# A change to a kernel

A Trainium2 kernel in raw Bass. Each change is traced through the code before it is run; then its result is given, and at the end why.

## The inputs

From the reference program:

~~~python
D_MODEL = 1024
BATCH = 1
SEQ = 512
DEPTH = 1
HEAD_DIM = 64
ATTN_PAIRS = ((128, 1), (512, 4), (2048, 16))
ATTN_GROUPS = 3
ATTN_HEADS_PER_GROUP = 8
ATTN_BLOCK = 64
ROPE_THETA = 10000.0
RET_HEADS = 8
RET_QK_DIM = 64
RET_V_DIM = 128
RET_CHUNK = 128
MOE_GROUPS = 8
MOE_EXPERTS_PER_GROUP = 8
MOE_N_EXPERTS = MOE_GROUPS * MOE_EXPERTS_PER_GROUP
MOE_TOP_K = 2
MOE_HIDDEN = 512
MOE_BLOCK = 128
NORM_EPS = 1e-6
ATTN_W = ATTN_GROUPS * ATTN_HEADS_PER_GROUP * HEAD_DIM
ATTN_OUT_W = ATTN_HEADS_PER_GROUP * HEAD_DIM
RET_QK_W = RET_HEADS * RET_QK_DIM
RET_V_W = RET_HEADS * RET_V_DIM
IN_SPLIT_POINTS = (ATTN_W, 2 * ATTN_W, 3 * ATTN_W,
                   3 * ATTN_W + RET_QK_W, 3 * ATTN_W + 2 * RET_QK_W,
                   3 * ATTN_W + 2 * RET_QK_W + RET_V_W,
                   3 * ATTN_W + 2 * RET_QK_W + 2 * RET_V_W)
IN_W = IN_SPLIT_POINTS[-1] + 2 * D_MODEL
DEPTH_2 = 2
D_MIX = D_MODEL
MLA_HEADS = 4
MLA_NOPE = 128
MLA_ROPE = 64
MLA_V = 128
def setup_inputs(seed=0):
    out = dict(first_inputs(seed))
    for name, value in second_inputs(seed + 1).items():
        if name != "x":
            out[name + "_2"] = value
    return out
def setup_inputs(seed=0):
    import zlib
    import numpy as np
    out = dict(_drawn_inputs(seed))
    spreads = {}
    factors = {'b_branch_gate': 5.31,
     'ret_gn_w': 2.783,
     'moe_b_group': 6.992,
     'moe_b_expert': 3.96,
     'norm_final_w': 2.682,
     'g_qn_2': 8.0,
     'g_kvn_2': 8.0,
     's_pool_2': 8.0,
     'b_mconv_2': 8.0,
     'b_i_2': 64.0,
     'g_mh_2': 8.0,
     'b_fconv_2': 8.0}
    for name, (base, spread) in spreads.items():
        noise = np.random.default_rng([zlib.crc32(name.encode()), seed]).standard_normal(out[name].shape)
        drawn = base * np.exp(spread * noise) if base else spread * noise
        out[name] = __import__('jax').numpy.asarray(drawn.astype(out[name].dtype))
    for name, factor in factors.items():
        out[name] = (out[name] * factor).astype(out[name].dtype)
    return out
~~~

## The kernel

This version passes the check below. Parts that the changes do not touch are left out, as marked.

~~~python
import numpy as np
import concourse.bass as bass
from concourse import mybir
from contextlib import ExitStack
f32 = mybir.dt.float32
i32 = mybir.dt.int32
ALU = mybir.AluOpType
ACT = mybir.ActivationFunctionType
AX = mybir.AxisListType
P = 128
S = 512
T = S // P
D = 1024
KT = D // P
EPS = 1e-6
NEG = -1.0e30
AG, AH, HD = 3, 8, 64
# ... lines 18 to 20 left out
RH, RK, RV = 8, 64, 128
WB = 2 * S - P
WOFF = S - P
CW = 384
class Tick:
# ... lines 26 to 31 left out
    def wait(self, n):
        self.eng.wait_ge(self.sem, n)
# ... lines 34 to 68 left out
    at, out = 0, {}
# ... lines 70 to 89 left out
RET_UNITS = [u for u in UORDER if u[0] == "ret"]
# ... lines 91 to 127 left out
class Space:
    def __init__(self, arena, at=0):
        self.arena, self.at = arena, at
    def __call__(self, *shape):
        n = int(np.prod(shape))
        v = self.arena[:, self.at:self.at + n]
        self.at += n
        assert self.at <= ARENA, self.at
        if len(shape) == 2:
            v = v.rearrange("p (a b) -> p a b", a=shape[0])
        if len(shape) == 3:
            v = v.rearrange("p (a b c) -> p a b c", a=shape[0], b=shape[1])
        return v
# ... lines 141 to 144 left out
    m.arena = arena
    sp = Space(arena)
    m.h = sp(T, D)
    m.aT = sp(KT, S)
# ... lines 149 to 155 left out
    sp = Space(arena, m.free)
    at = sp.at
# ... lines 158 to 163 left out
    m.gnw, m.gate_b, m.half = sp(D), sp(16), sp(1)
    m.ring_at = sp.at
    m.ring = [sp(KT, CW) for _ in range(NSLOT)]
    at = sp.at
# ... lines 168 to 188 left out
    at = sp.at
# ... lines 190 to 233 left out
    return sum(n for _, n, _ in MLOADS[c])
def load_chunk(sp, A, m, G, c):
    n = load_width(c)
    at = KT * P * sum(load_width(i) for i in range(c))
    src = A["w_in"][at:at + KT * P * n].rearrange("(p k n) -> p k n", p=P, k=KT)
    sp.dma_start(m.ring[c % NSLOT][:, :, 0:n], src).then_inc(G[f"w_in{c % NSLOT}"], 16)
def steps_of_chunk(c):
    return [s for s in range(NPROJ) if chunk_no(s) == c]
def first_of_mixer(sp, A, m, G):
    consts = A["consts"]
    cols, _ = const_columns()
# ... lines 245 to 250 left out
    sp.dma_start(m.tabs.rearrange("p a b -> p (a b)"),
                 consts[:, cols["fwd"][0]:cols["fwd"][0] + 3 * WB]).then_inc(G["tables_in"], 16)
# ... lines 253 to 257 left out
    need = Need(sp)
# ... lines 259 to 291 left out
def pe_mixer(nc, pe, m, G, banks):
    need = Need(pe)
    for s in range(NSTEP):
        if s < NPROJ:
# ... lines 296 to 300 left out
            for k in range(KT):
# ... lines 302 to 304 left out
                else:
                    rows = m.aT[:, k, t::4] if kind == "A" and b else m.aT[:, k, tile(t)]
# ... lines 307 to 317 left out
        if u and u[0] == "att":
# ... lines 319 to 323 left out
            for i, (h, g, t, bank, col, ks) in enumerate(ATT_PARTS[part]):
                rows = slice(HD * h, HD * h + HD)
# ... lines 326 to 329 left out
        if u and u[0] == "ret":
            _, hp, k, _ = u
            r, rows = RET_UNITS.index(u), slice(RK * k, RK * k + RK)
# ... lines 333 to 373 left out
def act_mixer(nc, act, A, m, G, banks):
    need = Need(act)
    step = Tick(act, G["act_step"])
    for s in range(NSTEP):
# ... lines 378 to 403 left out
        if s - 1 in ROPES:
# ... lines 405 to 407 left out
            src = banks[2][:, 0:2 * P].rearrange("p (i c) -> p i c", i=2)
            if kind == "A":
                need(G["s_done"], 2 * ATT_BANKS * (a - 1))
                dst = m.qk[a % 2][:, b, :, tile(t)]
            else:
                need(G["rs_done"], 8 * (a - 1))
                dst = m.rqk[a % 2][:, :, tile(t)]
            act.activation(dst, src, ACT.Copy).then_inc(G["qk_ready"], 1)
# ... lines 416 to 437 left out
        if u and u[0] == "att":
# ... lines 439 to 441 left out
            for hs, g, ts, bank, col in ATT_OUT[part]:
                n = HD * len(hs) * len(ts)
                src = banks[bank][:, col:col + n].rearrange("p (t h d) -> p t h d", t=len(ts), h=len(hs))
# ... lines 445 to 459 left out
def dve_mixer(nc, dve, m, G, banks):
    need = Need(dve)
# ... lines 462 to 464 left out
    neg, z, r, r2, s, lo = (m.ls[:, i, :] for i in range(6))
    step.wait(step(dve.tensor_scalar(neg, x, -1.0, None, ALU.mult)))
# ... lines 467 to 469 left out
    step.wait(step(dve.tensor_scalar(r2, z, 2.0, None, ALU.add)))
    step.wait(step(dve.reciprocal(r2, r2)))
    step.wait(step(dve.tensor_tensor(r, z, r2, ALU.mult)))
    step.wait(step(dve.tensor_tensor(r2, r, r, ALU.mult)))
    step.wait(step(dve.tensor_scalar(s, r2, 1.0 / 19, 1.0 / 17, ALU.mult, ALU.add)))
    for k in (15, 13, 11, 9, 7, 5, 3, 1):
        step.wait(step(dve.tensor_tensor(s, s, r2, ALU.mult)))
        step.wait(step(dve.tensor_scalar(s, s, 1.0 / k, None, ALU.add)))
    step.wait(step(dve.tensor_tensor(s, s, r, ALU.mult)))
    dve.scalar_tensor_tensor(m.lg.rearrange("p a b -> p (a b)"), s, -2.0, lo, ALU.mult, ALU.add)\
       .then_inc(G["lg_ready"], 1)
    for sn in range(NSTEP):
# ... lines 482 to 497 left out
        if u and u[0] == "att":
# ... lines 499 to 516 left out
            step.wait(step.n)
# ... lines 518 to 524 left out
        if u and u[0] == "ret":
# ... lines 526 to 529 left out
            for kt in range(T):
                need(G["rs_done"], 4 * r + kt + 1)
                c0 = WOFF - kt * P
# ... lines 533 to 536 left out
        if u and u[0] == "ret":
# ... lines 538 to 541 left out
            step.wait(k)
# ... lines 543 to 549 left out
            step.wait(step.n)
# ... lines 551 to 563 left out
def dve_mix_weights(dve, step, need, m, G, q):
# ... lines 565 to 567 left out
    step.wait(step(dve.tensor_tensor(m.top, tops[0], tops[1], ALU.max)))
    step.wait(step(dve.tensor_tensor(m.top, m.top, tops[2], ALU.max)))
    for g in range(AG):
        ins = dve.tensor_tensor(m.dif[:, g, :].rearrange("p (t h) -> p t h", t=T), tops[g], m.top, ALU.subtract)
# ... lines 572 to 574 left out
def dve_mix(dve, step, need, m, G, q):
# ... lines 576 to 582 left out
    step.wait(n)
    step.wait(step(dve.tensor_tensor(m.sden, m.wden[:, 0, :], m.wden[:, 1, :], ALU.add)))
    step.wait(step(dve.tensor_tensor(m.sden, m.sden, m.wden[:, 2, :], ALU.add)))
    step.wait(step(dve.reciprocal(m.sden, m.sden)))
    step.wait(step(dve.tensor_tensor(m.wden, m.dif, m.sden.unsqueeze(1).broadcast_to([P, AG, T * 2]), ALU.mult)))
# ... lines 588 to 592 left out
    step.wait(n)
    step.wait(step(dve.tensor_tensor(parts[0], parts[0], parts[1], ALU.add)))
    dve.tensor_tensor(y, parts[0], parts[2], ALU.add).then_inc(G["y_done"], 1)
def pool_mixer(nc, pool, A, m, G, y_slots):
    need = Need(pool)
# ... lines 598 to 600 left out
    pool.dma_start(y_slots[MAIN * CAP:, :].rearrange("(p a) (h n) -> p (a h) n", p=P, h=2),
                   zero.unsqueeze(1).broadcast_to([P, MORE * CAP // P * 2, 512])).then_inc(G["y_zeroed"], 16)
    step = Tick(pool, G["pool_step"])
    pool.memset(m.half, -0.5).then_inc(G["pool_step"], 1)
    step.n += 1
    for s in range(NSTEP):
# ... lines 607 to 614 left out
        if u and u[0] == "ret":
# ... lines 616 to 618 left out
            step.wait(step(pool.tensor_tensor(m.dt[r % 2], m.e12[:, 0, :], m.e12[:, 1, :], ALU.mult)))
# ... lines 620 to 622 left out
        if u and u[0] == "ret":
            r, (_, hp, k, _) = RET_UNITS.index(u), u
            need(G["var_ready"], r + 1)
            step.wait(step(pool.tensor_scalar(m.rstd, m.bmv[:, :, 1], EPS, None, ALU.add)))
# ... lines 627 to 632 left out
            step.wait(step(pool.tensor_tensor(m.rn2, m.rn, m.rg[hp % 2][:, :, tile(k)], ALU.mult)))
            w = m.gnw[:, tile(r)].unsqueeze(1).broadcast_to([P, T, RV])
            pool.tensor_tensor(m.y_ret[:, :, tile(r)], m.rn2, w, ALU.mult).then_inc(G["ry_ready"], 1)
def mixer_block(nc, m, G, banks, A, y_slots, by_token):
    with nc.Block() as block:
        @block.sync
        def _(sp):
            consts = A["consts"]
            cols, _ = const_columns()
            def table(dst, name, sem):
                a, n = cols[name]
                sp.dma_start(dst, consts[:, a:a + n]).then_inc(G[sem], 16)
# ... lines 645 to 667 left out
    sp = Space(m.arena, at)
# ... lines 669 to 677 left out
    for _ in range(n):
# ... lines 679 to 683 left out
def norm_block(nc, m, G, banks, v, kind, dst, w, b=None, eps=EPS, nln=0, runs=False, further=None, first=None, weight_in=False):
# ... lines 685 to 787 left out
    at = m.rqk_at
# ... lines 789 to 793 left out
def merge_block(nc, m, G, banks, A):
    merge_memory(m)
    with nc.Block() as block:
# ... lines 797 to 816 left out
        def _(pe):
            for i in range(3 * T):
# ... lines 819 to 821 left out
                src = m.y_att[:, t, :] if k == 0 else m.y_ret[:, t, 512 * (k - 1):512 * k]
# ... lines 823 to 875 left out
CAP = 32
# ... lines 877 to 889 left out
    sp = Space(arena, m.free)
# ... lines 891 to 895 left out
    m.before, m.ones = sp(P), sp(P)
# ... lines 897 to 909 left out
    m.G = sp(T, P)
# ... lines 911 to 915 left out
    at = sp.at
# ... lines 917 to 937 left out
def loads_of_router(sp, m, G, A):
    cols, _ = const_columns()
    consts = A["consts"]
    def load(dst, src):
        sp.dma_start(dst, src, allow_slow_non_contiguous=True).then_inc(G["rw_in"], 16)
# ... lines 943 to 946 left out
    for dst, name in ((m.iota, "iota"), (m.before, "before"), (m.ones, "ones"), (m.piota, "piota")):
        load(dst, consts[:, cols[name][0]:cols[name][0] + cols[name][1]])
    for at in range(WSLOT):
# ... lines 950 to 952 left out
def sp_moe(sp, m, G, A, eb_dram):
    def loads(i, n):
        for x in range(n):
            pp, j = x // 6, x % 6
            sp.wait_ge(G["up_done" if j < 4 else "down_done"], 4 * i + pp + 1)
# ... lines 958 to 967 left out
    with sp.If(n > 0):
        sp.wait_ge(G["up_done"], NE // 2)
# ... lines 970 to 976 left out
def pe_moe(pe, m, G, banks):
# ... lines 978 to 991 left out
        ins = pe.matmul(banks[7][:, 0:NE], m.ones, m.both[:, u, :], start=(u == 0), stop=(u == T - 1))
# ... lines 993 to 1001 left out
    def pair(i, pp, last):
# ... lines 1003 to 1014 left out
        ins.then_inc(G["up_done"], 1)
# ... lines 1016 to 1074 left out
def act_moe(act, m, G, banks, y_slots):
# ... lines 1076 to 1089 left out
    def experts(i, last):
        for pp in range(4):
            h, pr = pp // 2, pp % 2
            act.wait_ge(G["up_done"], 4 * i + pp + 1)
# ... lines 1094 to 1097 left out
            act.activation(m.ht, turned[:, :, 0:2 * CAP], ACT.Copy).then_inc(G["ht_ready"], 1)
            act.wait_ge(G["yo_ready"], 4 * i + pp + 3)
            rows = y_slots[bass.ds(8 * CAP * i + 2 * CAP * pp, 2 * CAP), :]
# ... lines 1101 to 1131 left out
def dve_moe(dve, m, G, banks):
    step = Tick(dve, G["r_step"])
    def do(ins):
        step.wait(step(ins))
    def over(x, n):
        return x.unsqueeze(2).broadcast_to([P, T, n])
    def first(x, top, oh, idx, tmp):
        do(dve.tensor_reduce(top, x, AX.X, ALU.max))
        do(dve.tensor_tensor(tmp, x, over(top, 8), ALU.is_equal))
        i8 = m.iota[:, 0:8].unsqueeze(1).broadcast_to([P, T, 8])
# ... lines 1142 to 1148 left out
        ins = dve.tensor_tensor(m.lg[:, t, :], banks[t][:, 0:NG + NE], m.rb, ALU.add)
        step(ins)
    step.wait(T)
# ... lines 1152 to 1154 left out
    step(dve.tensor_tensor(m.r8[0], gl, over(gmax, 8), ALU.subtract))
    step.wait(step.n)
# ... lines 1157 to 1159 left out
    do(dve.tensor_tensor(pr, el, m.r8[2].unsqueeze(3).broadcast_to([P, T, NG, GE]), ALU.mult))
# ... lines 1161 to 1166 left out
    do(dve.tensor_tensor(m.r1[2], m2, m1, ALU.subtract))
    dve.sem_inc(G["r_exp_in"], 1)
    eid = m.k8[0]
    for k, i in enumerate((i1, i2)):
        do(dve.scalar_tensor_tensor(eid[:, k, :], gidx, float(GE), i, ALU.mult, ALU.add))
        i64 = m.iota[:, 0:NE].unsqueeze(1).broadcast_to([P, T, NE])
        do(dve.tensor_tensor(m.pick[k], i64, over(eid[:, k, :], NE), ALU.is_equal))
    step(dve.tensor_tensor(m.both, m.pick[0], m.pick[1], ALU.add))
    step.wait(step.n)
# ... lines 1176 to 1192 left out
    def picks(width, n0):
        io = m.iota[:, 0:width].unsqueeze(1).broadcast_to([P, T, width])
        for k, g in enumerate((m.G1, m.G)):
            dve.tensor_tensor(g[:, :, 0:width], io,
                              m.yrel[:, k, :].unsqueeze(2).broadcast_to([P, T, width]),
# ... lines 1198 to 1209 left out
    do(dve.tensor_tensor(m.e64[3], m.e64[2], m.e64[1], ALU.subtract))
    for k in range(2):
        do(dve.tensor_tensor(prod, m.pick[k], m.e64[3].unsqueeze(1).broadcast_to([P, T, NE]), ALU.mult))
# ... lines 1213 to 1218 left out
    do(dve.scalar_tensor_tensor(ost, ost, float(MAIN - 1), eid, ALU.add, ALU.subtract))
# ... lines 1220 to 1289 left out
QL, KL, RP = 384, 256, 64
# ... lines 1291 to 1293 left out
DFF = 2816
NJ = DFF // P
# ... lines 1296 to 1299 left out
LSLOT = 3
NLN = 1 + 2 * L2
SLOT = KT * 512
NBLK = T * (T + 1) // 2
def layer_memory(arena):
# ... lines 1305 to 1310 stand in the diff
    m.nw, m.nb = sp(D), sp(D)
    m.lncol = sp(NLN, 2 * KT)
    m.nst, m.nmv = sp(T, 12), sp(T, 2)
    m.nss, m.nve, m.nrs, m.nmr, m.nrms = (sp(T) for _ in range(5))
    m.nhalf2 = sp(1)
    m.raw_at = at = sp.at
    m.raw = sp(T, RAW)
    n = Space(arena, at)
    m.ssb, m.pt = n(NBLK * P), n(NBLK * P)
    at = sp.at
    m.so = sp(T, XH * XD)
    m.fw = Space(arena, at)(D)
    m.trig_at = sp.at
    m.cos, m.sin, m.nsin = (sp(T, HD // 2) for _ in range(3))
    m.trig = Space(arena, m.trig_at)(3 * T * HD // 2)
# ... lines 1326 to 1331 left out
    m.wf = sp(NJ, 4)
# ... lines 1333 to 1339 left out
    at = sp.at
    m.yg = [Space(arena, at + D * i)(D) for i in range(2 * T)]
    m.lT = sp(6, S)
    m.sdx = [Space(arena, at + 1280 * i)(1280) for i in range(2)]
    m.kra, m.krb, m.krr = sp(T, 2, 32), sp(T, 2, 32), sp(T, 2 * RP)
    at = sp.at
    m.xp = Space(arena, at)(T, 256)
# ... lines 1347 to 1353 left out
    at = sp.at
    m.xq = sp(2, 3 + S)
    m.cv = sp(2, S)
    m.hm = Space(arena, at)(T * XH, XD)
    m.hmt = Space(arena, at)(T, XH * XD)
# ... lines 1359 to 1363 left out
    at = sp.at
    m.yp = Space(arena, at)(2, S)
    m.wt = sp(NBLK * P)
    m.ssq, m.rs2, m.rs1 = sp(2, T), sp(2, T), sp(2, T)
    m.mixT = m.aT
    f = Space(arena, m.ff_at)
    m.hidT = f(NJ, S)
    m.ff_gp = f.at
# ... lines 1372 to 1381 stand in the diff
    "l_small": 16 * 9, "lw_in0": 16 * 3, "lw_in1": 16 * 4, "lw_in2": 16 * 2, "l_proj": 34,
    "l_read": 30, "l_pre": 3, "l_latent_rs": 2, "l_latent": 2, "l_kr": 1, "l_turn": 8, "l_turned": 8,
    "l_rope": 4, "l_rot": 4, "l_qturn": 4, "l_qT": 4, "l_gate": 2, "l_gexp": 2, "l_logf": 1,
    "l_cum": 1, "l_a": 1, "l_arow": 1, "l_cm": 1, "l_cmT": 1, "l_pool": 2, "l_poolr": 2, "l_pw": 2,
    "l_pmix": 2, "l_conv": 2, "l_cT": 2, "l_mqk": 4, "l_mqkr": 4, "l_s": 16, "l_negm": 4,
# ... lines 1387 to 1394 stand in the diff
           "n_h", "n_out"]
class At:
    def __init__(self, G, eng, layer):
        self.G, self.eng, self.layer, self.seen = G, eng, layer, {}
    def __call__(self, name, n):
# ... lines 1400 to 1405 left out
        self.eng, self.G, self.seen = eng, G, {}
# ... lines 1407 to 1410 left out
class Own:
# ... lines 1412 to 1417 left out
    def wait(self, n):
        self.eng.wait_ge(self.sem, n)
    def do(self, ins):
        self.wait(self(ins))
# ... lines 1422 to 1436 left out
def log_sigmoid(own, dve, x, tmps, out, exp_in, exp_wait):
    neg, z, r, r2, s, lo = tmps
    own.do(dve.tensor_scalar(neg, x, -1.0, None, ALU.mult))
    own(dve.tensor_scalar(lo, x, 0.0, None, ALU.min))
# ... lines 1441 to 1451 left out
    return dve.scalar_tensor_tensor(out, s, -2.0, lo, ALU.mult, ALU.add)
# ... lines 1453 to 1466 left out
def slot_view(m, i):
    return m.slots[i].rearrange("p (k n) -> p k n", k=KT)
# ... lines 1469 to 1474 left out
def ffn_slot(l, c):
    a, b, s = mixer_slots(l)
    return (s, a, b)[c % 3]
FIRST = ([(t, i) for t in range(T) for i in range(2)],
         [(0, 0), (1, 0), (0, 1), (1, 1), (2, 0), (2, 1), (3, 0), (3, 1)])
def head_rows(h):
    return slice(64 * (h % 2), 64 * (h % 2) + 64)
def ln_rows(sp, m, G, A, v):
# ... lines 1483 to 1485 left out
    if v:
        sp.wait_ge(G["n_h"], T * v)
# ... lines 1488 to 1492 left out
def pe_ln_turn(pe, m, G, banks, ln, v, t):
    ln("n_z", T * v + t + 1)
    for half in range(2):
        for j in range(4):
            ins = pe.transpose(row_banks(banks, v, t)[half][:, tile(j)], m.z[:, t, tile(4 * half + j)], m.ident)
        ins.then_inc(G["n_turn"], 1)
def pe_ln_ready(ln, v, t):
    ln("n_a0", T * v + t + 1)
    ln("n_a1", T * v + t + 1)
# ... lines 1502 to 1505 left out
def act_ln_turned(act, m, G, banks, ln, v, t):
    ln("n_col", 16)
    ln("n_turn", 2 * (T * v + t) + 1)
    for k in range(4):
        ins = act.activation(m.aT[:, k, tile(t)], row_banks(banks, v, t)[0][:, tile(k)], ACT.Identity,
                             scale=m.lncol[:, v, k:k + 1], bias=m.lncol[:, v, KT + k:KT + k + 1])
    ins.then_inc(G["n_a0"], 1)
def dve_ln_turned(dve, m, G, banks, ln, v, t):
    ln("n_col", 16)
    ln("n_turn", 2 * (T * v + t) + 2)
    for k in range(4, KT):
        ins = dve.tensor_scalar(m.aT[:, k, tile(t)], row_banks(banks, v, t)[1][:, tile(k - 4)], m.lncol[:, v, k:k + 1],
                                m.lncol[:, v, KT + k:KT + k + 1], ALU.mult, ALU.add)
    ins.then_inc(G["n_a1"], 1)
def dve_ln_moments(dve, own, m, G, t, ready):
    for i in range(2):
        if ready[i]:
            own.wait(ready[i])
        n = own(dve.bn_stats(m.nst[:, t, 6 * i:6 * i + 6], m.h[:, t, 512 * i:512 * i + 512]))
    own.wait(n)
    own.do(dve.bn_aggr(m.nmv[:, t, :], m.nst[:, t, :]))
    dve.tensor_scalar(m.nve[:, t:t + 1], m.nmv[:, t, 1:2], LN_EPS, None, ALU.add).then_inc(G["n_var"], 1)
def dve_ln_added(dve, own, m, G, banks, ln, need, name, v, t):
    ln("n_h", T * v)
    ready = []
    for half in range(2):
        need(name, 2 * t + half + 1)
        x = m.h[:, t, 512 * half:512 * half + 512]
        ready.append(own(dve.scalar_tensor_tensor(x, x, ALPHA, row_banks(banks, v, t)[half][:, :], ALU.mult, ALU.add)))
# ... lines 1535 to 1542 left out
def pool_ln_rows(pool, own, m, G, ln, v):
    ln("n_w", 32 * (v + 1))
    for t in range(T):
        ln("n_z", T * v + t + 1)
        own.do(pool.tensor_tensor(m.h[:, t, :], m.z[:, t, :], m.nw, ALU.mult))
        pool.tensor_tensor(m.h[:, t, :], m.h[:, t, :], m.nb, ALU.add).then_inc(G["n_h"], 1)
def sp_tables(sp, m, G, A):
    cols, _ = const_columns()
    at, n = {}, 0
    for k, x in later_constants().items():
        at[k] = slice(n, n + x.shape[1])
        n += x.shape[1]
    c2, c = A["consts2"], cols["cos"][0]
    for dst, src in ((m.trig, A["consts"][:, c:c + 3 * T * HD // 2]), (m.causal, c2[:, at["causal"]]),
# ... lines 1557 to 1560 left out
        sp.dma_start(dst, src).then_inc(G["later_in"], 16)
def sp_layer_mixer(sp, need, before, m, G, A, l):
    a, b, c = mixer_slots(l)
    w = A["w_in_2"][l].rearrange("(k p) n -> p k n", p=P)
    def load(name, dst, src):
        sp.dma_start(dst, src, allow_slow_non_contiguous=True).then_inc(G[name], 16)
    if l:
        before(*done(6, 1))
    load("lw_in0", slot_view(m, a)[:, :, 0:QL], w[:, :, 0:QL])
    if l:
        before(*done(6, 3))
    load("lw_in1", slot_view(m, b)[:, :, 0:KL + RP], w[:, :, QL:C_XP])
    load("lw_in1", slot_view(m, b)[:, :, KL + RP:KL + RP + 8], w[:, :, C_IF:C_IF + 8])
# ... lines 1574 to 1584 left out
    for dst, name in ((m.wp, "w_pool_2"), (m.wmq, "w_mq_2"), (m.wmk, "w_mk_2")):
# ... lines 1586 to 1599 left out
def pe_layer_mixer(pe, need, ln, m, G, banks, l):
# ... lines 1601 to 1637 left out
    def turn(x):
        t, part = x // 2, x % 2
# ... lines 1640 to 1643 left out
        for j in range(3):
            src = m.krr[:, t, :] if part and j == 2 else m.raw[:, t, tile(3 * part + j)]
# ... lines 1646 to 1667 left out
        ins = pe.transpose(banks[5][0:XH, tile(t)], m.g[9][:, t, :], m.ident)
# ... lines 1669 to 1671 left out
    for pr in range(2):
        need("l_read", 12)
        for gg in range(2):
            g, rows = 2 * pr + gg, slice(64 * gg, 64 * gg + 64)
# ... lines 1676 to 1688 left out
    for pr in range(2):
        need("l_poolr", pr + 1)
        for gg in range(2):
            rows = slice(64 * gg, 64 * gg + 64)
# ... lines 1693 to 1697 left out
        ins = pe.transpose(banks[4][:, 16 + XH * t:16 + XH * t + XH], m.cm[0:XH, tile(t)],
                           m.ident[0:XH, 0:XH])
# ... lines 1700 to 1711 left out
    for y in range(4):
# ... lines 1713 to 1715 left out
        for hh in range(2):
            rows = slice(64 * hh, 64 * hh + 64)
# ... lines 1718 to 1782 left out
        for half, i in enumerate((a, b)):
# ... lines 1784 to 1806 left out
def act_layer_mixer(act, need, ln, m, G, banks, l):
    for n in range(18):
# ... lines 1809 to 1821 left out
        if n < 8:
            t, i = FIRST[l > 0][n]
            c0, width, lat = ((0, QL, QL), (QL, 328, KL))[i]
# ... lines 1825 to 1828 left out
        elif n < 12:
            act.activation(m.xp[:, n - 8, :], bank[:, 0:256], ACT.Copy).then_inc(G["l_read"], 1)
        elif n < 14:
            act.activation(m.xq[:, n - 12, 3:], bank[:, :], ACT.Copy).then_inc(G["l_read"], 1)
# ... lines 1833 to 1837 left out
    for pr in range(2):
        need("l_pool", pr + 1)
        act.activation(m.yp[:, pr, :], banks[6 + pr][:, :], ACT.Copy).then_inc(G["l_poolr"], 1)
# ... lines 1841 to 1848 left out
    for n in range(22, 26):
        need("l_proj", n + 1)
        act.activation(m.vt[:, n - 22, :], banks[n % 2][:, :], ACT.Copy).then_inc(G["l_read"], 1)
# ... lines 1852 to 1862 left out
    for n in range(26, 34):
        need("l_proj", n + 1)
        dst = m.knT[:, n - 26, :] if n < 30 else m.qnT[:, n - 30, :]
        act.activation(dst, banks[n % 2][:, :], ACT.Copy).then_inc(G["l_read"], 1)
    need("l_gate", 2)
    act.activation(m.g[11], m.g[10], ACT.Exp, scale=-1.0).then_inc(G["l_gexp"], 1)
    for h in range(MH + 1):
# ... lines 1870 to 1877 left out
        if h:
            need("l_pv", h)
            act.activation(m.mixT[:, h - 1, :], banks[3][:, :], ACT.Copy).then_inc(G["l_pvr"], 1)
        if h < MH:
            for i, (b, c, n) in enumerate(((1, 4, 4), (2, 8, 2), (3, 0, 4))):
                need("l_pt", 3 * h + i + 1)
                need("l_pv", h)
                act.activation(m.pt[:, P * c:P * (c + n)], banks[b][:, 0:P * n], ACT.Copy).then_inc(G["l_ptr"], 1)
    for pr, b in ((0, 1), (1, 2)):
        need("l_ret", pr + 1)
        act.activation(m.mixT[:, 6 + pr, :], banks[b][:, :], ACT.Copy).then_inc(G["l_retr"], 1)
def pool_layer_mixer(pool, need, before, own, m, G, l):
# ... lines 1890 to 1894 left out
    for i, width in enumerate((QL, KL)):
        need("l_read", 7 + i)
        own.do(pool.tensor_scalar(m.rs1[:, i, :], m.ssq[:, i, :], 1.0 / width, EPS, ALU.mult, ALU.add))
        pool.tensor_tensor(m.rs2[:, i, :], m.rs1[:, i, :], m.nhalf2.broadcast_to([P, T]), ALU.pow)\
# ... lines 1899 to 1901 left out
    pool.tensor_tensor(m.so, m.so, m.gmh.unsqueeze(1).broadcast_to([P, T, XH * XD]), ALU.mult)\
# ... lines 1903 to 1909 left out
    for h in range(MH):
        need("l_var", h + 1)
        pool.tensor_tensor(m.lrs, m.lve, m.nhalf2.broadcast_to([P, T]), ALU.pow).then_inc(G["l_rs"], 1)
def dve_layer_mixer(dve, need, own, m, G, banks):
# ... lines 1914 to 1916 left out
    for i, (c0, width) in enumerate(((0, QL), (QL, KL))):
        need("l_latent_rs", i + 1)
        x = m.raw[:, :, c0:c0 + width]
        dve.tensor_tensor(x, x, m.rs2[:, i, :].unsqueeze(2).broadcast_to([P, T, width]), ALU.mult)\
           .then_inc(G["l_latent"], 1)
    x = m.raw[:, :, QL + KL:QL + KL + RP].rearrange("p t (two d) -> p t two d", two=2)
    own(dve.tensor_tensor(m.kra, x, m.cos.unsqueeze(2).broadcast_to([P, T, 2, 32]), ALU.mult))
# ... lines 1924 to 1929 left out
    own(dve.tensor_tensor(gi, m.raw[:, :, 704:708], m.gb[:, 0:4].unsqueeze(1).broadcast_to([P, T, 4]), ALU.add))
    own.do(dve.tensor_tensor(x, m.raw[:, :, 708:712], m.gb[:, 4:8].unsqueeze(1).broadcast_to([P, T, 4]), ALU.add))
    log_sigmoid(own, dve, x, m.g[0:6], m.g[7], lambda ins: ins.then_inc(G["l_gate"], 1),
                lambda: need("l_gexp", 1)).then_inc(G["l_logf"], 1)
    def turned(x):
        t, part = x // 2, x % 2
        need("l_turn", x + 1)
        dve.tensor_tensor(m.lT[:, 3 * part:3 * part + 3, tile(t)],
                          banks[2 + part][:, 0:3 * P].rearrange("p (a c) -> p a c", a=3),
                          m.gain6[:, 3 * part:3 * part + 3].unsqueeze(2).broadcast_to([P, 3, P]),
# ... lines 1940 to 1959 left out
    dve.tensor_tensor(a, gi, b, ALU.subtract).then_inc(G["l_a"], 1)
# ... lines 1961 to 1967 left out
    for t in range(T):
# ... lines 1969 to 1972 left out
        cos = m.cos[:, t, :].unsqueeze(1).unsqueeze(1).broadcast_to([P, 4, 2, 32])
        sin = m.sin[:, t, :].unsqueeze(1).broadcast_to([P, 4, 32])
        nsin = m.nsin[:, t, :].unsqueeze(1).broadcast_to([P, 4, 32])
# ... lines 1976 to 1983 left out
    def head_moments(h):
        for t in range(T):
            n = own(dve.bn_stats(m.lst[:, t, :], m.hm[:, XH * t + h, :]))
        own.wait(n)
        for t in range(T):
            n = own(dve.bn_aggr(m.lmv[:, t, :], m.lst[:, t, :]))
        own.wait(n)
        dve.tensor_scalar(m.lve, m.lmv[:, :, 1], LN_EPS, None, ALU.add).then_inc(G["l_var"], 1)
    def head_normed(h):
        need("l_sg", 1)
        need("l_rs", h + 1)
        for t in range(T):
            x = m.hm[:, XH * t + h, :]
            n = own(dve.tensor_scalar(x, x, m.lmv[:, t, 0:1], m.lrs[:, t:t + 1], ALU.subtract, ALU.mult))
        own.wait(n)
        x = g4(m.hm)[:, :, h, :]
        dve.tensor_tensor(x, x, m.so[:, :, XD * h:XD * h + XD], ALU.mult).then_inc(G["l_mo"], 1)
    def recurrent_out(h):
# ... lines 2002 to 2007 left out
        dve.tensor_tensor(g4(m.hm)[:, :, h, :], x[:, :, 0:XD], d.unsqueeze(2).broadcast_to([P, T, XD]),
# ... lines 2009 to 2012 left out
    for h in range(MH + 1):
        if h < MH:
            need("l_cmb", h + 1)
            need("l_sd", h)
            for st in range(T):
                w = S - P * st
                ins = dve.scalar_tensor_tensor(m.wt[:, sd_at(st):sd_at(st) + w], banks[6][:, P * st:],
                                               a[:, st, h:h + 1], m.wmask[:, 0:w], ALU.subtract, ALU.max)
            ins.then_inc(G["l_wd"], 1)
            need("l_pt", 3 * h)
            for i, t in enumerate(QORDER):
# ... lines 2024 to 2028 left out
            own.wait(n)
# ... lines 2030 to 2053 left out
def sp_ffn(sp, need, m, G, A, l):
    up = A["w_up_2"][l].rearrange("(k p) n -> p k n", p=P)
    down = A["w_down_2"][l].rearrange("(k p) n -> p k n", p=P)
    for c in range(14):
# ... lines 2058 to 2061 left out
        else:
            need("f_a", 2 * (c - 3) + 2)
        s = ffn_slot(l, c)
        if c < 11:
            v = slot_view(m, s)
            sp.dma_start(v[:, :, 0:256], up[:, :, 256 * c:256 * c + 256]).then_inc(G[f"f_in{c % 3}"], 16)
            sp.dma_start(v[:, :, 256:512], up[:, :, DFF + 256 * c:DFF + 256 * c + 256])\
              .then_inc(G[f"f_in{c % 3}"], 16)
        else:
# ... lines 2071 to 2079 stand in the diff
    return 16 * sum(2 if i < 11 else 1 for i in range(c % 3, c + 1, 3))
NPAIR = NJ // 2
KE = 10
SEVEN = (
    (((0, 0), "+", (0, 1)), ((1, 1),), ((0, 0, "-"), (0, 1, "+"))),
    (((0, 0),), ((0, 1), "-", (1, 1)), ((0, 1, "+"), (1, 1, "+"))),
    (((0, 1), "-", (1, 1)), ((1, 0), "+", (1, 1)), ((0, 0, "+"),)),
    (((1, 1),), ((1, 0), "-", (0, 0)), ((0, 0, "+"), (1, 0, "+"))),
    (((0, 0), "+", (1, 1)), ((0, 0), "+", (1, 1)), ((0, 0, "+"), (1, 1, "+"))),
    (((1, 0), "-", (0, 0)), ((0, 0), "+", (0, 1)), ((1, 1, "+"),)),
    (((1, 0), "+", (1, 1)), ((0, 0),), ((1, 0, "+"), (1, 1, "-"))))
SUMMED_A = [i for i, x in enumerate(SEVEN) if len(x[0]) > 1]
SUMMED_B = [i for i, x in enumerate(SEVEN) if len(x[1]) > 1]
# ... lines 2093 to 2100 stand in the diff
    return (4, 6, 2, 0)[i % 4]
def added(i, u):
    return 2 * sum(len(x[2]) for x in SEVEN[:i]) + (u + 1) * len(SEVEN[i][2])
def hid_rows(m, p, half, parity):
    return m.hidT[:, 2 * p + parity, 2 * P * half:2 * P * half + 2 * P]
# ... lines 2106 to 2127 stand in the diff
        for part in (slice(0, 3 * P), slice(3 * P, S)) if j == 0 else (slice(0, S),):
            if part.start:
                pe_ln_turn(pe, m, G, banks, ln, 2 * l + 1, 3)
                pe_ln_ready(ln, 2 * l + 1, 3)
            for half, name, free in ((1, "f_g", "f_gcopy"), (0, "f_a", "f_hid")):
                need(free, j - 1)
                for k in range(KT):
                    c0 = 256 * half + P * (j % 2)
                    ins = pe.matmul(banks[2 * (j % 2) + half][:, part], w[:, k, c0:c0 + P], m.aT[:, k, part],
# ... lines 2137 to 2142 stand in the diff
        if len(x) > 1:
            g = NPAIR * SUMMED_A.index(i) + n
            need("f_as", g + 1)
            rows = m.asum[g % len(m.asum)]
        else:
            need("f_hid", 2 * p + 2)
# ... lines 2149 to 2155 stand in the diff
            weights = down_weights(m, l, p, *w[0])
        ins = pe.matmul(banks[seven_banks(i) + u][:, :], rows[:, tile(u)], weights,
                        start=(n == 0), stop=(n == NPAIR - 1))
        if n == NPAIR - 1:
# ... lines 2160 to 2168 stand in the diff
        for n in range(NPAIR if i < 6 else NBOTH):
            for u in range(2):
                product(i, n, u)
        if i == 5 and l + 1 < L2:
            need("f_evac", added(3, 1))
            pe_ln_turn(pe, m, G, banks, ln, 2 * l + 2, 0)
    if l + 1 < L2:
        need("f_evac", added(4, 1))
        pe_ln_turn(pe, m, G, banks, ln, 2 * l + 2, 1)
    for u in range(2):
        for n in range(NBOTH, NPAIR):
            product(6, n, u)
# ... lines 2181 to 2212 stand in the diff
    for i in SUMMED_B:
        a, op, b = SEVEN[i][1]
        for n, p in enumerate(pairs(i)):
            if i == SUMMED_B[-1] and n == 8:
                for t in range(2):
                    pool_ln_power(pool, m, G, ln, 2 * l + 2, t)
            if g >= len(m.bsum):
                o = g - len(m.bsum)
                need(*done(SUMMED_B[o // NPAIR], o % NPAIR))
            need_weights(need, p)
            pool.tensor_tensor(m.bsum[g % len(m.bsum)], down_weights(m, l, p, *a), down_weights(m, l, p, *b), SIGN[op])\
                .then_inc(G["f_bs"], 1)
# ... lines 2225 to 2227 left out
def dve_hid_sums(dve, need, m, G, i, ns):
    a, op, b = SEVEN[i][0]
    for n in ns:
        p = pairs(i)[n]
        g = NPAIR * SUMMED_A.index(i) + n
        need("f_hid", 2 * p + 2)
        if g >= len(m.asum):
            o = g - len(m.asum)
            need(*done(SUMMED_A[o // NPAIR], o % NPAIR))
        elif g >= 4:
            need("f_a", NJ)
        dve.tensor_tensor(m.asum[g % len(m.asum)], hid_rows(m, p, *a), hid_rows(m, p, *b), SIGN[op])\
           .then_inc(G["f_as"], 1)
def dve_down(dve, need, own, ln, m, G, banks, l):
    v = 2 * l + 2
    every = range(NPAIR)
    before = {}
    def add(i, u):
        need("f_down", 2 * i + u + 1)
        n = added(i, u) - len(SEVEN[i][2])
        for half, c, sign in SEVEN[i][2]:
            t = 2 * half + u
            x = m.h[:, t, 512 * c:512 * c + 512]
            if (t, c) in before:
                need("f_evac", before[t, c])
                ins = dve.tensor_tensor(x, x, banks[seven_banks(i) + u][:, :], SIGN[sign])
            else:
                ins = dve.scalar_tensor_tensor(x, x, ALPHA, banks[seven_banks(i) + u][:, :], ALU.mult, SIGN[sign])
            ins.then_inc(G["f_evac"], 1)
            n += 1
            before[t, c] = n
    def moments(t):
        need("f_evac", max(before[t, 0], before[t, 1]))
        dve_ln_moments(dve, own, m, G, t, (0, 0))
    def last(t):
# ... lines 2263 to 2265 left out
        own.do(dve.scalar_tensor_tensor(x, x, m.nmv[:, t, 0:1], m.nw, ALU.subtract, ALU.mult))
# ... lines 2267 to 2273 left out
    ln("n_h", T * v)
    dve_hid_sums(dve, need, m, G, 0, every[4:])
    for i in (0, 1):
        for u in range(2):
            add(i, u)
        if i == 0:
            dve_hid_sums(dve, need, m, G, 2, every)
    for u in range(2):
        add(2, u)
    dve_hid_sums(dve, need, m, G, 4, every)
    for u in range(2):
        add(3, u)
    dve_hid_sums(dve, need, m, G, 5, every)
# ... lines 2287 to 2289 left out
    dve_hid_sums(dve, need, m, G, 6, every[:6])
    finish(0, 1)
    dve_hid_sums(dve, need, m, G, 6, every[6:])
# ... lines 2293 to 2310 left out
    before = None
    for l in range(L2):
        need = At(G, sp, l)
        sp_layer_mixer(sp, need, before, m, G, A, l)
        sp_ffn(sp, need, m, G, A, l)
        before = need
# ... lines 2317 to 2321 left out
    ln = Need2(pe, G)
# ... lines 2323 to 2325 left out
        need = At(G, pe, l)
# ... lines 2327 to 2329 left out
    ln = Need2(act, G)
# ... lines 2331 to 2341 left out
        need = At(G, act, l)
# ... lines 2343 to 2352 left out
def pool_layers(pool, m, G, y_slots):
    ln = Need2(pool, G)
# ... lines 2355 to 2359 left out
    own = Own(pool, G["l_pl"], G["own_counts"])
# ... lines 2361 to 2366 left out
    before = None
    for l in range(L2):
        need = At(G, pool, l)
        pool_layer_mixer(pool, need, before, own, m, G, l)
        for t in range(T):
            pool_ln_power(pool, m, G, ln, 2 * l + 1, t)
        for i in range(2):
# ... lines 2374 to 2379 stand in the diff
        before = need
def dve_layers(dve, m, G, banks):
    ln = Need2(dve, G)
    own = Own(dve, G["l_dve"], G["own_counts"])
    def combine(t, k):
# ... lines 2385 to 2388 left out
    def mean_square(t):
        ln("n_sq", t + 1)
        dve.tensor_scalar(m.nss[:, t:t + 1], m.nss[:, t:t + 1], 1.0 / D, EPS, ALU.mult, ALU.add)\
# ... lines 2392 to 2413 left out
    for l in range(L2):
        need = At(G, dve, l)
        dve.wait_ge(G["later_in"], 16 * 7 * (l + 1))
        dve_layer_mixer(dve, need, own, m, G, banks)
        for t in range(T):
            dve_ln_added(dve, own, m, G, banks, ln, need, "l_out", 2 * l + 1, t)
            if t:
# ... lines 2421 to 2427 stand in the diff
        @block.sync
        def _(sp):
            sp_layers(sp, m, G, A, out)
        @block.tensor
        def _(pe):
# ... lines 2433 to 2443 left out
def program(nc, A, outs):
    ctx = ExitStack()
    with ctx:
        arena = ctx.enter_context(nc.sbuf_tensor("arena", [P, ARENA], f32))
        banks = [ctx.enter_context(nc.psum_tensor(f"bank{i}", [P, 512], f32)) for i in range(8)]
        G = {n: ctx.enter_context(nc.semaphore(n)) for n in NORM_SEMS + ["ident_in", "later_in", "sent", "y_zeroed"]}
        G["norm_w_at"] = G["pool_at"] = G["dve_at"] = 0
        y_slots = nc.dram_tensor("y_slots", ((MAIN + MORE) * CAP, D), f32, kind="Internal").ap()
        own = take(nc, G, [f"x_in{t}" for t in range(T)] + MIXER_SEMS + MERGE_SEMS)
# ... lines 2453 to 2473 left out
    own = ExitStack()
    for n in names:
        G[n] = own.enter_context(nc.semaphore(n))
# ... lines 2477 to 2482 left out
def host_layout(inputs):
    a = {k: np.ascontiguousarray(v) for k, v in inputs.items()}
    def cols(x):
        n, f = x.shape[1:]
        return np.ascontiguousarray(x.reshape(-1, n, f // P, P).transpose(0, 3, 2, 1))
    a["gain_cols"] = np.concatenate([cols(a["g_qn_2"][:, None])[..., 0], cols(a["g_kvn_2"][:, None])[..., 0]], 2)
    a["w_in"] = by_load(a["w_in"][0])
    a["gate_bias"] = np.concatenate([a["b_i_2"], a["b_f_2"]], 1)
    a["mconv_cols"] = cols(np.concatenate([a["w_mconv_2"], a["b_mconv_2"][:, None]], 1))
    a["fconv_cols"] = cols(np.concatenate([a["w_fconv_2"], a["b_fconv_2"][:, None]], 1))
    a["s_pool_cols"] = cols(a["s_pool_2"][:, None])[..., 0]
    rows = [(a["ln0_g_2"], a["ln0_b_2"])]
    for l in range(L2):
        rows += [(a["ln1_g_2"][l], a["ln1_b_2"][l]), (a["ln2_g_2"][l], a["ln2_b_2"][l])]
    a["ln_cols"] = cols(np.stack([np.concatenate([g, b])[None] for g, b in rows]))[..., 0].transpose(1, 0, 2)
# ... lines 2498 to 2502 left out
def kernel(**inputs):
# ... lines 2504 to 2508 left out
    out = nc.dram_tensor("out", (1, S, D), f32, kind="ExternalOutput").ap()
# ... lines 2510 to 2512 left out
~~~

## The check

Each version is built for the chip and then run in the instruction-level simulator with its race detector on. The run must end, and the outputs must be finite and agree with the reference within bounds. A version can fail by a data race, a semaphore race, a deadlock, NaN or inf, wrong values, a read of memory that it has not written, or a refusal by the build. The simulator fills memory that was never written with NaN and refuses most reads of bytes that still belong to an earlier tile. The race detector takes semaphore waits and drains, with what follows from them, as order. Queue order serves between TensorE's matmuls and transposes, except in the row-tile case below; on another engine it does not order a compute instruction's write after an earlier compute instruction's read, whatever the distance. It also counts as data races, when nothing orders them, two engines on one PSUM bank and 32-partition quadrant, reads included; two matmuls from different row tiles of one tiling mode into one bank and quadrant; and two Pool instructions in which different Q7 cores both read or both write the same 16 partitions, the cores being counted from each operand's start partition. A wait on an engine's compute instruction covers its earlier compute instructions. Most reads of SBUF or PSUM bytes last written under another tensor's name are refused, padding included.

## Change 1, to the kernel above

~~~diff
--- before.py
+++ after.py
@@ -1305,6 +1305,7 @@
     m = persistent(arena)
     sp = Space(arena, m.free)
     at = sp.at
+    m.z_at = at
     m.z = sp(T, D)
     n = Space(arena, at)
     m.qnT, m.knT = n(MH, S), n(MH, S)
@@ -1372,10 +1373,12 @@
     m.gp = [f(2 + S) for _ in range(2)]
     m.gconv = [f(S) for _ in range(2)]
     m.gs = [f(S) for _ in range(2)]
+    m.wsum = [Space(arena, m.z_at + S * i)(KT // 2, P) for i in range(8)]
     m.bsum = [Space(arena, m.ff_gp + S * i)(S) for i in range(6)]
     m.asum = [f(2 * P) for _ in range(4)] + [m.aT[:, k, 2 * P:] for k in range(KT)]
     raw = Space(arena, m.raw_at)
-    m.wd = [raw(7, D), f(3, D)]
+    m.tsum = [Space(arena, m.raw_at + D * i)(KT // 2, 2 * P) for i in range(5)]
+    m.wd = [raw(5, D), raw(2, D), f(3, D)]
     assert raw.at <= m.slots_at
     return m
 LAYER_COUNTS = {
@@ -1387,8 +1390,8 @@
     "l_exp": 16, "l_sc": 4, "l_pt": 12, "l_ptr": 12, "l_pv": 4, "l_pvr": 4, "l_cmb": 4, "l_ms": 12,
     "l_wd": 4, "l_we": 4, "l_sd": 4, "l_pv2": 4, "l_hm": 4, "l_var": 4, "l_rs": 4,
     "l_sg": 1, "l_mo": 4, "l_ret": 2, "l_retr": 2, "l_out": 8,
-    "f_in0": 16 * 9, "f_in1": 16 * 9, "f_in2": 16 * 7, "f_e": 32, "f_zero": 1, "f_g": 22, "f_a": 22, "f_gcopy": 22,
-    "f_conv": 22, "f_silu": 22, "f_hid": 22, "f_down": 14, "f_down_k": 70, "f_as": 55, "f_bs": 55, "f_evac": 24,
+    "f_in0": 16 * 9, "f_in1": 16 * 9, "f_in2": 16 * 7, "f_e": 48, "f_zero": 1, "f_g": 62, "f_a": 22, "f_gcopy": 42,
+    "f_conv": 22, "f_silu": 22, "f_hid": 22, "f_down": 14, "f_down_k": 70, "f_as": 55, "f_ts": 5, "f_bs": 155, "f_evac": 24,
 }
 STEPS2 = ["l_dve", "l_pl"]
 LN_SEMS = ["n_w", "n_col", "n_sq", "n_rvar", "n_rpow", "n_var", "n_pow", "n_nmr", "n_z", "n_turn", "n_a0", "n_a1",
@@ -2071,9 +2074,12 @@
             k = KE + 4 * (c - 11)
             v = m.slots[s].rearrange("p (k n) -> p k n", n=D)
             sp.dma_start(v, down[:, k:k + 4, :]).then_inc(G[f"f_in{c % 3}"], 16)
+            if c == 13:
+                need("f_a", NJ)
+                sp.dma_start(m.wd[0], down[:, 5:KE, :]).then_inc(G["f_e"], 16)
         if c == 4:
-            sp.dma_start(m.wd[0], down[:, 0:7, :]).then_inc(G["f_e"], 16)
-            sp.dma_start(m.wd[1], down[:, 7:KE, :]).then_inc(G["f_e"], 16)
+            sp.dma_start(m.wd[1], down[:, 0:2, :]).then_inc(G["f_e"], 16)
+            sp.dma_start(m.wd[2], down[:, 2:5, :]).then_inc(G["f_e"], 16)
         if c == 8:
             ln_rows(sp, m, G, A, 2 * l + 2)
 def ffn_in(c):
@@ -2093,8 +2099,25 @@
 SIGN = {"+": ALU.add, "-": ALU.subtract}
 LAST_PAIRS = (5, 6, 9, 10, 7, 8, 0, 1, 2, 3, 4)
 NBOTH = 6
+PAIRS = (0, 1, 5, 6, 7, 8, 9, 10, 2, 3, 4)
 def pairs(i):
-    return LAST_PAIRS if i == 6 else tuple(range(NPAIR))
+    return LAST_PAIRS if i == 6 else PAIRS
+NPLAIN = 2
+UP = (1, 3, 0, 5, 2, 6, 4)
+UP_SUMMED = [i for i in UP if len(SEVEN[i][1]) > 1]
+def up_banks(j):
+    return 0 if j % 2 else 4
+def up_done(j, b):
+    if b == 3:
+        return "f_a", j + 1
+    return "f_g", (NPLAIN + 3 * (j - NPLAIN) + b + 1 if j >= NPLAIN else j + 1)
+def copied(j, part):
+    return NPLAIN + 2 * (j - NPLAIN) + part + 1 if j >= NPLAIN else j + 1
+def up_weights(m, l, j, parity, half):
+    c0 = 256 * half + P * (j % 2)
+    return slot_view(m, ffn_slot(l, j // 2))[:, 4 * parity:4 * parity + 4, c0:c0 + P]
+def up_rows(m, half, parity):
+    return m.aT[:, 4 * parity:4 * parity + 4, 2 * P * half:2 * P * half + 2 * P]
 def done(i, n):
     return ("f_down", 2 * i + 2) if n == NPAIR - 1 else ("f_down_k", (NPAIR - 1) * i + n + 1)
 def seven_banks(i):
@@ -2106,22 +2129,24 @@
 def down_weights(m, l, p, parity, half):
     k = 2 * p + parity
     cols = slice(512 * half, 512 * half + 512)
-    if k < 7:
-        return m.wd[0][:, k, cols]
+    if k < 2:
+        return m.wd[1][:, k, cols]
+    if k < 5:
+        return m.wd[2][:, k - 2, cols]
     if k < KE:
-        return m.wd[1][:, k - 7, cols]
+        return m.wd[0][:, k - 5, cols]
     v = m.slots[ffn_slot(l, 11 + (k - KE) // 4)].rearrange("p (k n) -> p k n", n=D)
     return v[:, (k - KE) % 4, cols]
 def need_weights(need, p):
     if p < KE // 2:
-        need("f_e", 32)
+        need("f_e", 32 if p < 2 else 48)
     else:
         c = 11 + (2 * p - KE) // 4
         need(f"f_in{c % 3}", ffn_in(c))
 def pe_ffn(pe, need, ln, m, G, banks, l):
     for t in range(3):
         pe_ln_ready(ln, 2 * l + 1, t)
-    for j in range(NJ):
+    for j in range(NPLAIN):
         c = j // 2
         need(f"f_in{c % 3}", ffn_in(c))
         w = slot_view(m, ffn_slot(l, c))
@@ -2137,6 +2162,31 @@
                                     start=(k == 0), stop=(k == KT - 1))
                 if part.stop == S:
                     ins.then_inc(G[name], 1)
+    def up_product(j, n):
+        i = UP[n]
+        x, w, _ = SEVEN[i]
+        if len(x) > 1:
+            need("f_ts", SUMMED_A.index(i) + 1)
+            rows = m.tsum[SUMMED_A.index(i)]
+        else:
+            rows = up_rows(m, *x[0])
+        if len(w) > 1:
+            g = len(UP_SUMMED) * (j - NPLAIN) + UP_SUMMED.index(i)
+            need("f_bs", g + 1)
+            weights = m.wsum[g % len(m.wsum)]
+        else:
+            weights = up_weights(m, l, j, *w[0])
+        out = banks[up_banks(j) + n // 2][:, 256 * (n % 2):256 * (n % 2) + 256]
+        for k in range(KT // 2):
+            ins = pe.matmul(out, weights[:, k, :], rows[:, k, :], start=(k == 0), stop=(k == KT // 2 - 1))
+        if n % 2 or n == 6:
+            ins.then_inc(G[up_done(j, n // 2)[0]], 1)
+    for j in range(NPLAIN, NJ):
+        need(f"f_in{(j // 2) % 3}", ffn_in(j // 2))
+        if j > NPLAIN:
+            need("f_hid", j - 1)
+        for n in range(len(UP)):
+            up_product(j, n)
     def product(i, n, u):
         p = pairs(i)[n]
         x, w, _ = SEVEN[i]
@@ -2149,7 +2199,7 @@
             rows = hid_rows(m, p, *x[0])
         if len(w) > 1:
             g = NPAIR * SUMMED_B.index(i) + n
-            need("f_bs", g + 1)
+            need("f_bs", len(UP_SUMMED) * (NJ - NPLAIN) + g + 1)
             weights = m.bsum[g % len(m.bsum)]
         else:
             need_weights(need, p)
@@ -2160,9 +2210,9 @@
             ins.then_inc(G["f_down"], 1)
         elif u:
             ins.then_inc(G["f_down_k"], 1)
+    need("f_hid", NJ - 1)
     for i in range(len(SEVEN)):
         if i == 2:
-            need("f_gcopy", NJ)
             need("f_hid", NJ)
         if i >= 4:
             need("f_evac", added(i - 4, 1))
@@ -2181,32 +2231,78 @@
 def act_ffn(act, need, m, G, banks):
     for j in range(NJ + 1):
         if j < NJ:
-            need("f_g", j + 1)
+            need(*up_done(j, 0))
             need("f_conv", j - 1)
-            act.activation(m.gp[j % 2][:, 2:], banks[2 * (j % 2) + 1][:, :], ACT.Copy).then_inc(G["f_gcopy"], 1)
+            if j < NPLAIN:
+                act.activation(m.gp[j % 2][:, 2:], banks[2 * (j % 2) + 1][:, :], ACT.Copy).then_inc(G["f_gcopy"], 1)
+            else:
+                for part, dst in enumerate((m.gp[j % 2][:, 2:], m.hidT[:, j, :])):
+                    src = banks[up_banks(j)][:, 256 * part:256 * part + 256]
+                    act.activation(dst.rearrange("p (a b) -> p a b", a=2), src.unsqueeze(1).broadcast_to([P, 2, 256]),
+                                   ACT.Copy).then_inc(G["f_gcopy"], 1)
         if j:
             need("f_conv", j)
             need("f_hid", j - 2)
             act.activation(m.gs[(j - 1) % 2], m.gconv[(j - 1) % 2], ACT.Silu).then_inc(G["f_silu"], 1)
-def dve_ffn(dve, need, own, m, G, banks):
+def dve_ffn(dve, need, own, ln, m, G, banks, l):
+    for name in ("n_a0", "n_a1"):
+        ln(name, T * (2 * l + 2))
+    for i, x in enumerate(SUMMED_A):
+        p, op, q = SEVEN[x][0]
+        dve.tensor_tensor(m.tsum[i], up_rows(m, *p), up_rows(m, *q), SIGN[op]).then_inc(G["f_ts"], 1)
     need("f_zero", 1)
-    for j in range(NJ + 1):
-        if j == 10:
-            dve_hid_sums(dve, need, m, G, 0, range(4))
-        if j < NJ:
-            gc, gp = m.gconv[j % 2], m.gp[j % 2]
-            need("f_gcopy", j + 1)
-            need("f_silu", j - 1)
-            own.do(dve.tensor_scalar(gc, gp[:, 0:S], m.wf[:, j, 0:1], m.wf[:, j, 3:4], ALU.mult, ALU.add))
-            own.do(dve.scalar_tensor_tensor(gc, gp[:, 1:1 + S], m.wf[:, j, 1:2], gc, ALU.mult, ALU.add))
-            dve.scalar_tensor_tensor(gc, gp[:, 2:2 + S], m.wf[:, j, 2:3], gc, ALU.mult, ALU.add)\
-               .then_inc(G["f_conv"], 1)
-        if j:
-            i = j - 1
-            need("f_a", i + 1)
-            need("f_silu", i + 1)
-            dve.tensor_tensor(m.hidT[:, i, :], banks[2 * (i % 2)][:, :], m.gs[i % 2], ALU.mult)\
-               .then_inc(G["f_hid"], 1)
+    def hidden(j):
+        need("f_silu", j + 1)
+        if j < NPLAIN:
+            need("f_a", j + 1)
+            a = banks[2 * (j % 2)][:, :]
+        else:
+            a = m.hidT[:, j, :]
+        dve.tensor_tensor(m.hidT[:, j, :], a, m.gs[j % 2], ALU.mult).then_inc(G["f_hid"], 1)
+    for j in range(NJ):
+        gc, gp = m.gconv[j % 2], m.gp[j % 2]
+        need("f_gcopy", copied(j, 0))
+        if j >= NPLAIN:
+            if j == 15:
+                dve_hid_sums(dve, need, m, G, 0, range(4))
+            hidden(j - 1)
+            b1, b2, b3 = (banks[up_banks(j) + b] for b in (1, 2, 3))
+            lo, hi = slice(0, 256), slice(256, S)
+            g, a = gp[:, 2:], m.hidT[:, j, :]
+            need("f_gcopy", copied(j, 1))
+            need(*up_done(j, 1))
+            own(dve.tensor_tensor(g, g, b1[:, :], ALU.add))
+            n = own(dve.tensor_tensor(a[:, lo], a[:, lo], b1[:, lo], ALU.subtract))
+            need(*up_done(j, 2))
+            own.wait(n)
+            own(dve.tensor_tensor(g[:, hi], g[:, hi], b2[:, hi], ALU.subtract))
+            n = own(dve.tensor_tensor(a, a, b2[:, :], ALU.add))
+            need(*up_done(j, 3))
+            own.wait(n)
+            own(dve.tensor_tensor(g[:, hi], g[:, hi], b3[:, lo], ALU.add))
+            own.do(dve.tensor_tensor(a[:, lo], a[:, lo], b3[:, lo], ALU.add))
+        need("f_silu", j - 1)
+        own.do(dve.tensor_scalar(gc, gp[:, 0:S], m.wf[:, j, 0:1], m.wf[:, j, 3:4], ALU.mult, ALU.add))
+        own.do(dve.scalar_tensor_tensor(gc, gp[:, 1:1 + S], m.wf[:, j, 1:2], gc, ALU.mult, ALU.add))
+        dve.scalar_tensor_tensor(gc, gp[:, 2:2 + S], m.wf[:, j, 2:3], gc, ALU.mult, ALU.add).then_inc(G["f_conv"], 1)
+        if 0 < j < NPLAIN:
+            hidden(j - 1)
+    hidden(NJ - 1)
+def pool_up(pool, need, ln, m, G, l):
+    v = 2 * l + 1
+    ln("n_turn", 2 * T * (v + 1))
+    ln("n_h", T * (v + 1))
+    g = 0
+    for j in range(NPLAIN, NJ):
+        need(f"f_in{(j // 2) % 3}", ffn_in(j // 2))
+        for i in UP_SUMMED:
+            a, op, b = SEVEN[i][1]
+            if g >= len(m.wsum):
+                o = g - len(m.wsum)
+                need(*up_done(NPLAIN + o // len(UP_SUMMED), UP.index(UP_SUMMED[o % len(UP_SUMMED)]) // 2))
+            pool.tensor_tensor(m.wsum[g % len(m.wsum)], up_weights(m, l, j, *a), up_weights(m, l, j, *b), SIGN[op])\
+                .then_inc(G["f_bs"], 1)
+            g += 1
 def pool_down(pool, need, ln, m, G, l):
     need("f_hid", NJ)
     g = 0
@@ -2374,6 +2470,7 @@
             ins = pool.memset(m.gp[i][:, 0:2], 0.0)
         ins.then_inc(G["f_zero"], 1)
         pool_ln_rows(pool, own, m, G, ln, 2 * l + 1)
+        pool_up(pool, need, ln, m, G, l)
         pool_down(pool, need, ln, m, G, l)
         if l + 1 < L2:
             pool_ln_rows(pool, own, m, G, ln, 2 * l + 2)
@@ -2421,7 +2518,7 @@
                 dve_ln_turned(dve, m, G, banks, ln, 2 * l + 1, t - 1)
             dve_ln_shift(dve, m, G, ln, 2 * l + 1, t)
         dve_ln_turned(dve, m, G, banks, ln, 2 * l + 1, 3)
-        dve_ffn(dve, need, own, m, G, banks)
+        dve_ffn(dve, need, own, ln, m, G, banks, l)
         dve_down(dve, need, own, ln, m, G, banks, l)
 def layers_block(nc, m, G, banks, A, y_slots, out):
     with nc.Block() as block:
~~~

### Trace

**Step 1. The hunks in order.**
- `layer_memory`: `m.z_at` is recorded. `m.wsum` is 8 tiles of 512 words over z, and `m.tsum` is 5 tiles of 1024 words from `m.raw_at`. `m.wd` becomes 5, 2 and 3 rows.
- `LAYER_COUNTS`: f_e 48, f_g 62, f_gcopy 42, f_ts 5, f_bs 155.
- `sp_ffn`: two f_e loads at c == 4, and a third into `m.wd[0]` at c == 13.
- Helpers: `PAIRS`, `UP`, `up_banks`, `up_done`, `copied`, `up_weights`, `up_rows`.
- `down_weights` and `need_weights`: new rows, and waits of 32 or 48.
- `pe_ffn`: 2 plain j, then seven products per j. The f_bs offset is 100, and the f_gcopy wait is replaced by `need("f_hid", NJ - 1)`.
- `act_ffn`, `dve_ffn`, `pool_up` and their calls: copies, corrections and weight sums.

**Step 2. Is the algebra right?** Columns are n = 0..6 for products 1,3,0,5,2,6,4. Bank 0 holds p1 (g, both token halves) and p3 (a, both halves), and ACT broadcasts each of them. Bank 1 holds p0 (a lo minus, g lo plus) and p5 (g hi plus); `g + b1` and `a[lo] - b1[lo]` match. Bank 2 holds p2 (a lo) and p6 (a hi plus, g hi minus); `a + b2` and `g[hi] - b2[hi]` match. Bank 3 holds p4 for a lo and g hi, and both adds are present. The values are correct.

**Step 3. Counts.** f_g is 2 + 20·3 = 62, f_a is 2 + 20 = 22, and f_gcopy is 2 + 40 = 42. `SUMMED_A` = [0,2,4,5,6] gives five f_ts. `UP_SUMMED` = [1,3,5,2,4] gives 5·20 = 100, plus 55 is 155. f_e is 3·16 = 48. All agree. The creation of the f_ts semaphore is in left-out lines.

**Step 4. PSUM banks.** j=0 and j=1 use banks 0-3, j=2 uses 4-7, j=3 uses 0-3. At j=3 PE waits f_hid 2, so the readers of j=0 and j=1 are done. At j=4 it waits f_hid 3, and `hidden(2)` follows every correction of j=2. Could j=2 hit LayerNorm readers in its banks? `pe_ln_ready` for t=3 came earlier in PE order and covers both readers. ACT reads bank 0 only after n=1 ended that bank. A `start` in the right half clears bits for the bank, as the Trainium skill's PSUM page states, but the left half's group is already complete. j=21 leaves banks 0-3 busy. Products 0 and 1 use banks 4-7 after f_hid 21, and i == 2 waits f_hid 22. No conflict remains.

**Step 5. Can it deadlock?** ACT at j copies first, which needs f_conv j-1, then runs silu(j-1), which needs f_conv j. DVE finished conv(j-1) on its previous trip. DVE at j waits copied(j,0), then f_silu j in `hidden(j - 1)`. PE at j waits f_hid j-1 from j = 3 on, given by `hidden(j-2)` on trip j-1. At j == 15 the sums for pairs 0,1,5,6 need f_hid up to 14, and hidden(0..13) are done. The last trip ends with `hidden(NJ - 1)`, whose silu is ACT's trip 22. The chain advances.

**Step 6. wsum.** Eight tiles fill 4096 words, exactly z. Pool waits n_turn 2T(v+1) and n_h T(v+1), so PE and Pool have stopped reading z. From g=8 it waits for the bank of sum g-8. That bank needs at most the next sum, long since issued. Are slots overwritten under Pool? The load of c+3 waits for f_a of the pair, and PE's n=6 product waited for that j's last f_bs. Closed by `need("f_bs", g + 1)`.

**Step 7. tsum and wd.** tsum covers raw_at to +5120, the same bytes as `m.wd[0]`. That load waits `need("f_a", NJ)`, behind every PE read of tsum. `m.wd[1]` starts at +5120, so its early load misses tsum. DVE waits n_a0 and n_a1 at T(2l+2) before reading aT. The asum tiles in aT start at g >= 4, after f_a NJ.

**Step 8. DVE hazards.** The overlapping updates to g and a are separated by `own.wait(n)`, and the last add and both conv steps use `own.do`. `hidden` reads and writes `m.hidT[:, j, :]` elementwise in place. gp is reused by ACT only after f_conv j-1. The broadcast copy has 2×256 on both sides, PSUM to SBUF, legal for ScalarE. VectorE takes one PSUM input per instruction.

**Step 9. f_e: which DMAs can meet the wait of 32?** At c == 4 SP issues two DMAs, `down[:, 0:2, :]` and `down[:, 2:5, :]`, each +16. At c == 13, after `need("f_a", NJ)`, it issues `down[:, 5:KE, :]` on the same f_e. Consumers use `need("f_e", 32 if p < 2 else 48)`.

Who has waited for the first 32 before SP issues the third? SP never waits on f_e. PE's first f_e wait is product(0, 0, 0): i=0 has the single weight (1,1), pair 0, so it waits 32. That stands after PE's last up product, which raises f_a to 22, and after `need("f_hid", NJ - 1)`. Pool's first f_e wait is in `pool_down`, after f_hid NJ. DVE and ACT have none. So in layer 0 no wait on f_e itself stands ahead of f_a = 22.

**Step 10. Does anything else order them?** All three leave from SP, but queue order is not completion order. The Trainium skill's DMA page says completion is not FIFO per issuing engine, that each of up to 16 engines posts its own +1, and that two DMAs in flight on one semaphore can satisfy a wait before the earlier one has landed. If nothing else orders them, 32 could be reached by part of the third DMA's 16 plus an incomplete count from the first two, and `m.wd[1]` would then be read early. The later f_in waits concern other semaphores. Before the change both loads shared f_e, but every wait was for their full total of 32. The f_in semaphores do stay safe: load c+3 is issued after f_a of c's pairs, and PE waited for c's count before that.

**Step 11. Layer 1.** PE and Pool wait 48 for pair 2 in layer 0, so layer 1's base is complete, and the same question recurs at 48 + 32. Pairs 2 to 4 with 48 are sound.

**Step 12. Weighing.** Algebra, counts, banks, tile reuse and progress all close. What stays open is whether the wait for 32 on f_e can meet the third DMA's increment. If it is a missing order, it exists on every schedule, although in simulated timing the early loads probably landed long before. The values should come out right, so the forecast is that the race detector reports the semaphore, at PE's or Pool's first f_e wait in layer 0. The remaining doubt is whether the detector credits order among DMAs of one queue.

Verdict before the run: it fails with a semaphore race (chance of passing: 27 in 100).

### Result

The version passed the check. It also gave the right result on a Trainium2 chip.

## Why change 1 passed

A near version failed with a data race:

~~~text
RaceCondition: Single-core race (core 0)
READ(arena) without proper synchronization with prior op WRITE(arena) which is DVE instruction #1216, but this READ is only synchronized with DVE instructions through #1215.
Prior Instruction I-12042 : DVE TensorScalarPtr wait:S[n_turn]>=16 out=[dt.float32@arena_set+6528:[[53208, 128], [1, 128]]] in=[dt.float32@bank3_set:[[512, 128], [1, 128]], dt.float32@arena_set+14500:[[53208, 128], [1, 1]], dt.float32@arena_set+14508:[[53208, 128], [1, 1]]] op0=AluOpType.mult reverse0=False op1=AluOpType.add reverse1=False apply_transpose=False is_tensor_scalar_addr=False is_scalar_tensor_tensor=False is_tensor_tensor_scan=False negate_second_output=False 
[cut]
~~~

From that version to this one:

~~~diff
--- before.py
+++ after.py
@@ -2245,5 +2245,7 @@
             need("f_hid", j - 2)
             act.activation(m.gs[(j - 1) % 2], m.gconv[(j - 1) % 2], ACT.Silu).then_inc(G["f_silu"], 1)
-def dve_ffn(dve, need, own, m, G, banks):
+def dve_ffn(dve, need, own, ln, m, G, banks, l):
+    for name in ("n_a0", "n_a1"):
+        ln(name, T * (2 * l + 2))
     for i, x in enumerate(SUMMED_A):
         p, op, q = SEVEN[x][0]
@@ -2517,5 +2519,5 @@
             dve_ln_shift(dve, m, G, ln, 2 * l + 1, t)
         dve_ln_turned(dve, m, G, banks, ln, 2 * l + 1, 3)
-        dve_ffn(dve, need, own, m, G, banks)
+        dve_ffn(dve, need, own, ln, m, G, banks, l)
         dve_down(dve, need, own, ln, m, G, banks, l)
 def layers_block(nc, m, G, banks, A, y_slots, out):
~~~

The riskiest new read is the one that fills `m.tsum`: VectorE sums quarters of `m.aT`, some of whose blocks it wrote just before. The Trainium skill says VectorE's pipeline flush does not make a same-engine read-after-write safe; a semaphore wait does. The passing version has one: `ln(name, T * (2 * l + 2))` for `n_a0` and `n_a1`, 8 in layer 0. That covers four blocks of v = 0 and four of v = 1, the ScalarE half and the VectorE half.

The near version differs only by that wait. Its message names a write at `arena+6528`. With `m.h` taking 4096 words, that is 2432 into `m.aT`: k = 4, columns 384 to 511, block t = 3. The `n_turn` wait of 16 is `2 * (T * v + t) + 2` for v = 1, t = 3. The reader's text is cut. It is likely the sum for `SEVEN[2]`, `(0, 1), "-", (1, 1)`, the first to read token half 1, chunks 4 to 7. `SEVEN[0]` reads only token half 0.

In the kernel before the change PE read these blocks after `pe_ln_ready`, whose waits on both semaphores protected them.

The trace in hindsight. Step 12 went wrong. It took the third `f_e` load against `need("f_e", 32 if p < 2 else 48)` as a missing order that the checker would report. It reported nothing. Whether the checker credits order among DMAs issued from one engine was left open in step 12, yet it decided the forecast. The printed code does show the third load held behind `need("f_a", NJ)`, long after the c == 4 loads.

The passing version still has this pattern. The skill's DMA page warns that, with two DMAs in flight on one semaphore, a wait can pass on a later DMA's early increments. The chip run gave the right result, which does not prove the order.

Step 7 named the wait that matters, but only in one sentence. It did not say that VectorE itself wrote part of those blocks, nor work out which sum reads the newest one. Steps 2 to 6 recount correctly.

To carry over. When a change makes VectorE read a buffer that it and ScalarE have just filled, look for a wait on both completion semaphores at the count of the newest block, VectorE's own included. Treat a DMA semaphore shared with a much later load as a risk to state, not as a certain report.
